# A change to a kernel

A Trainium2 kernel in raw Bass. Each change is traced through the code before it is run; then its result is given, and at the end why.

## The inputs

From the reference program:

~~~python
D_MODEL = 1024
BATCH = 1
SEQ = 256
DEPTH = 1
F32 = jnp.float32
RMS_EPS = 1e-6
N_ATTN_HEADS = 8
ATTN_HEAD_DIM = 64
ATTN_W = N_ATTN_HEADS * ATTN_HEAD_DIM
IDX_HEADS = 16
IDX_DIM = 32
IDX_Q = IDX_HEADS * IDX_DIM
TOPK_MAX = 256
Q_BLOCK = 64
N_BUCKETS = 32
MAX_DISTANCE = 128
RWKV_HEADS = 8
RWKV_HEAD = 64
RWKV_W = RWKV_HEADS * RWKV_HEAD
DECAY_LORA = 64
ICLR_LORA = 64
GATE_LORA = 128
RWKV_IN = 3 * RWKV_W + DECAY_LORA + ICLR_LORA + GATE_LORA
GN_EPS = 64e-5
RWKV_START = 3 * ATTN_W + IDX_Q + IDX_DIM + IDX_HEADS
N_IN = RWKV_START + RWKV_IN + 2 * D_MODEL
IN_SPLITS = (ATTN_W, 2 * ATTN_W, 3 * ATTN_W, 3 * ATTN_W + IDX_Q,
             3 * ATTN_W + IDX_Q + IDX_DIM, RWKV_START,
             RWKV_START + RWKV_IN, RWKV_START + RWKV_IN + D_MODEL)
RWKV_SPLITS = (RWKV_W, 2 * RWKV_W, 3 * RWKV_W, 3 * RWKV_W + DECAY_LORA,
               3 * RWKV_W + DECAY_LORA + ICLR_LORA)
N_EXPERTS = 64
N_GROUPS = 8
TOPK_GROUPS = 4
MOE_TOPK = 8
EXPERT_FF = 256
def setup_inputs(seed=0):
    out = dict(first_inputs(seed))
    for name, value in second_inputs(seed + 1).items():
        if name != "x":
            out[name + "_2"] = value
    return out
def setup_inputs(seed=0):
    import zlib
    import numpy as np
    out = dict(_drawn_inputs(seed))
    spreads = {}
    factors = {'k_k': 5.738,
     'k_a': 5.149,
     'lnx_g': 5.054,
     'lnx_b': 5.701,
     'ev_norm_2': 2.919,
     'diff_lq1_2': 8.0,
     'diff_subln_2': 5.138,
     'mla_g_cq_2': 8.0,
     'mla_g_ckv_2': 8.0,
     'od_norm_2': 6.136,
     'xa_norm_2': 8.0,
     'xa_mem_norm_2': 8.0,
     'final_norm_2': 2.819}
    for name, (base, spread) in spreads.items():
        noise = np.random.default_rng([zlib.crc32(name.encode()), seed]).standard_normal(out[name].shape)
        drawn = base * np.exp(spread * noise) if base else spread * noise
        out[name] = jnp.asarray(drawn.astype(out[name].dtype))
    for name, factor in factors.items():
        out[name] = (out[name] * factor).astype(out[name].dtype)
    return out
~~~

## The kernel

This version passes the check below. Parts that the changes do not touch are left out, as marked.

~~~python
import math
from contextlib import ExitStack
import numpy as np
import concourse.bass as bass
from concourse import mybir
F32 = mybir.dt.float32
FR = mybir.dt.float32r
I32 = mybir.dt.int32
ACT = mybir.ActivationFunctionType
ALU = mybir.AluOpType
AX = mybir.AxisListType
P = 128
S = 256
TT = S // P
D = 1024
DC = D // P
DH = 64
QH = 8
# ... lines 19 to 21 left out
C = 64
NC = S // C
NE = 64
FF = 256
EC = FF // P
CAP = 64
NOVF = (S * 8 - 1) // CAP
NBLK = NE + NOVF
GRP = 8
RING = 8
# ... lines 32 to 37 left out
COLS = (("tshift_mu", 14), ("decay_w0", 4), ("iclr_a0", 4), ("k_k", 4), ("k_a", 4), ("r_k", 4),
        ("lnx_g", 4), ("lnx_b", 4), ("diff_subln_2", 1), ("mla_g_cq_2", 2), ("mla_g_ckv_2", 1))
COL = {}
_at = 0
for _name, _rows in COLS:
    COL[_name] = _at
    _at += _rows
NCOL = _at
# ... lines 46 to 68 left out
    pair = np.stack([(s[:, None] < s[None, :]), (s[:, None] <= s[None, :])], 1)
# ... lines 70 to 81 left out
    bucket = np.where(dist < 16, dist, np.minimum(large, 31))
# ... lines 83 to 92 left out
class Stage:
# ... lines 94 to 105 left out
    def sbuf(self, name, shape, dtype=F32):
        return self.ctx.enter_context(self.nc.sbuf_tensor(f"{self.name}_{name}", shape, dtype))
    def sem(self, name):
        sem = self.ctx.enter_context(self.nc.semaphore(f"{self.name}_{name}"))
        self.sems.append(sem)
        return sem
    def block(self):
        return self.nc.Block()
class Chain:
    def __init__(self, eng, sem):
        self.eng, self.sem, self.n = eng, sem, 0
    def step(self, ins):
        self.n += 1
        ins.then_inc(self.sem, 1)
        self.eng.wait_ge(self.sem, self.n)
        return ins
class Weights:
    def __init__(self, nc, ctx):
        self.slots = ctx.enter_context(nc.sbuf_tensor("weight_ring", [P, RING, SLOT], F32))
        self.landed = [ctx.enter_context(nc.semaphore(f"weights_landed_{i}")) for i in range(RING)]
        self.filled = ctx.enter_context(nc.semaphore("banks_filled"))
        self.n_filled = 0
        self.done_at = {}
        self.items = []
        self.index = {}
        self.issued = 0
        self.chosen = self.chosen_ready = None
        self.chosen_seen = False
    def plan(self, stage, key, source, chunks, cols):
        self.index[key] = len(self.items)
        self.items.append((stage, source, chunks, cols))
    def view(self, key):
        n = self.index[key]
        _, _, chunks, cols = self.items[n]
        return self.slots[:, n % RING, 0:chunks * cols].rearrange("p (c n) -> p c n", c=chunks)
    def arrived(self, pe, key):
        n = self.index[key]
        pe.wait_ge(self.landed[n % RING], 16 * (n // RING + 1))
    def load(self, sp, n):
        _, source, chunks, cols = self.items[n]
        if n >= RING:
            sp.wait_ge(self.filled, self.done_at[n - RING])
        dst = self.slots[:, n % RING, 0:chunks * cols].rearrange("p (c n) -> p c n", c=chunks)
# ... lines 149 to 157 left out
        else:
            sp.dma_start(dst, source).then_inc(self.landed[n % RING], 16)
class Hybrid:
    def __init__(self, nc, dram, out):
        self.nc, self.dram, self.out = nc, dram, out
        self.ctx = ExitStack()
        self.layer, self.scan, self.mixing = ExitStack(), ExitStack(), ExitStack()
        self.psum = self.ctx.enter_context(nc.psum_tensor("psum", [P, 8, 512], F32))
        self.w = Weights(nc, self.ctx)
        self.fetched = [self.ctx.enter_context(nc.semaphore(f"rows_{i}_fetched")) for i in range(8)]
        self.plan_weights()
    def keep(self, name, shape, within=None, side="left"):
        t = (within or self.ctx).enter_context(self.nc.sbuf_tensor(name, shape, F32, side=side))
        return t
    def plan_weights(self):
        d, w = self.dram, self.w
        def wide(stage, name, src, rows_by_chunk, c0, ncols, step=None):
            rows = src.shape[0]
            nk = rows // P
            step = step or SLOT // nk
            how = "(c p) n -> p c n" if rows_by_chunk else "(p c) n -> p c n"
            for i in range(0, ncols, step):
# ... lines 180 to 188 stand in the diff
        wide("z", "w_v", z, False, W_V, 512)
        wide("z", "w_iq", z, False, W_IQ, 512)
        wide("dsa", "w_ga", z, False, W_GA, D)
        wide("dsa", "w_gr", z, False, W_GR, D)
        wide("mix", "w_attn_br", d["w_attn_br"][0], True, 0, D)
        wide("mix", "w_rwkv_br", d["w_rwkv_br"][0], True, 0, D)
        wide("out", "w_out", d["w_out"][0], True, 0, D)
        wide("router", "router_w", d["router_w"][0], False, 0, NE)
# ... lines 197 to 225 left out
    def weight_loads(self, block, name):
# ... lines 227 to 233 left out
        def _(sp):
            w = self.w
            while w.issued < len(w.items) and (w.issued < RING or w.items[w.issued - RING][0] in done):
                w.load(sp, w.issued)
                w.issued += 1
    finished = frozenset()
    def products(self, name, units):
# ... lines 241 to 247 left out
        operand = units[-1].get("operand")
# ... lines 249 to 252 left out
        with Stage(nc, name) as st:
# ... lines 254 to 290 left out
            with nc.Block() as block:
# ... lines 292 to 314 left out
                def drains(eng, who):
                    chain = Chain(eng, steps[who])
                    upto = splits(eng, who)
                    if first_split < len(items):
                        for i, (a, b) in enumerate(parts):
                            if who == "act":
                                nc.scalar.activation(oh[:, a:b], operand[:, a:b], ACT.Copy).then_inc(op_high, 1)
                            else:
                                eng.wait_ge(op_high, i + 1)
# ... lines 324 to 326 left out
                    for i, u in enumerate(units):
                        upto(u["item"] + 1)
                        if u["engine"] == who:
                            eng.wait_ge(filled, base + i + 1)
                            if u["order"] > 1:
                                eng.wait_ge(drained[who], u["order"] - 1)
                            u["drain"](eng, self.psum[:, i % BANKS, :], chain).then_inc(drained[who], 1)
                @block.scalar
                def _(act):
                    drains(act, "act")
# ... lines 337 to 344 stand in the diff
        self.ident = K("identity", [P, P])
        self.blockones = K("head_block_ones", [P, P])
# ... lines 347 to 439 stand in the diff
            g = st.sbuf("gain", [P, D])
            y = st.sbuf("normed", [P, TT, D]) if normed is None else normed
            done = tokens if tokens is not None else y
            stat = st.sbuf("stat", [P, 8])
            landed, stored = st.sem("gain_landed"), st.sem("stored")
            half_sum, summed, rooted, ready, turned = (st.sem(s) for s in ("half_summed", "summed", "rooted", "ready", "turned"))
            drained, steps = {"act": st.sem("drained_by_act"), "dve": st.sem("drained_by_dve")}, st.sem("dve_steps")
            with nc.Block() as block:
                self.weight_loads(block, name)
                def drain(eng, who, copy):
                    for b in range(0 if who == "dve" else 1, 4, 2):
                        eng.wait_ge(turned, b + 1)
                        copy(dst[:, 2 * b:2 * b + 2, :],
                             self.psum[:, b, :].rearrange("p (c s) -> p c s", c=2)).then_inc(drained[who], 1)
                    eng.wait_ge(drained[who], 2)
                @block.scalar
                def _(act):
                    act.dma_start(g[:], gain_dram.partition_broadcast(P)).then_inc(landed, 16)
                    nc.scalar.activation(y[:, 1, :], x[:, 1, :], ACT.Square, accum_out=stat[:, 1:2]).then_inc(half_sum, 1)
                    nc.scalar.activation(stat[:, 7:8], self.ident[:, 0:1], ACT.Sqrt)
                    act.wait_ge(summed, 1)
                    nc.scalar.activation(stat[:, 2:4], stat[:, 0:2], ACT.Sqrt).then_inc(rooted, 1)
# ... lines 462 to 504 left out
        nc, ps = self.nc, self.psum
# ... lines 506 to 524 left out
                def _(act):
                    act.dma_start(g[:], gain_dram.rearrange("(p c) -> p c", p=P)).then_inc(landed, 16)
                    nc.scalar.activation(sq[:, 1, :], x[:, 1, :], ACT.Square, accum_out=stat[:, 1:2]).then_inc(half_sum, 1)
                    nc.scalar.activation(stat[:, 7:8], self.ident[:, 0:1], ACT.Sqrt)
                    act.wait_ge(summed, 1)
                    nc.scalar.activation(stat[:, 2:4], stat[:, 0:2], ACT.Sqrt).then_inc(rooted, 1)
# ... lines 531 to 551 left out
    def to_features(self, key, item_chunks, actT, nk, m0, dst, engine, first=True, last=True, func=None, cols=P):
        nc = self.nc
        def mms(bank, wv, xT):
            return [(bank[0:cols, j * S:(j + 1) * S],
                     [(wv[:, k, m * cols:(m + 1) * cols], xT[:, k, :]) for k in range(nk)])
                    for j, m in enumerate(m0)]
        def drain(eng, bank, chain):
            src = bank[0:cols, 0:len(m0) * S].rearrange("p (c s) -> p c s", c=len(m0))
            if engine == "act":
                return nc.scalar.activation(dst, src, func or ACT.Copy)
            return nc.vector.tensor_copy(dst, src)
        return dict(key=key, operand=actT, mms=mms, engine=engine, drain=drain, first=first, last=last)
    def to_tokens(self, key, actT, nk, c0, ncols, dst, engine, first=True, last=True):
        nc = self.nc
        def mms(bank, wv, xT):
            return [(bank[:, t * 256:t * 256 + ncols],
                     [(xT[:, k, t * P:(t + 1) * P], wv[:, k, c0:c0 + ncols]) for k in range(nk)])
                    for t in range(TT)]
        def drain(eng, bank, chain):
            src = bank.rearrange("p (t n) -> p t n", t=TT)[:, :, 0:ncols]
            if engine == "act":
                return nc.scalar.activation(dst, src, ACT.Copy)
            return nc.vector.tensor_copy(dst, src)
        return dict(key=key, operand=actT, mms=mms, engine=engine, drain=drain, first=first, last=last)
# ... lines 576 to 587 left out
        u.append(dict(key=("w_ikw", 0), mms=mms_ik, engine="dve", drain=drain_ik, last=False))
        u.append(self.to_tokens(("w_ikw", 0), self.hT, DC, ID, IH, self.iw[:, :, :], "dve", first=False))
        for nm, dst in (("w_q", self.qT), ("w_k", self.kT)):
# ... lines 591 to 597 left out
    def rwkv(self):
        nc = self.nc
        with ExitStack() as keep, ExitStack() as projected:
# ... lines 601 to 604 left out
            def T(name, shape):
                return keep.enter_context(nc.sbuf_tensor("rw_" + name, shape, F32))
            SC = [P, 4, S]
            gate, bonus, A, R, V, yT = (T(n, SC) for n in ("gate", "bonus", "A", "R", "V", "yT"))
            BK = T("BK", [P, 2, 4, S])
            B, K = BK[:, 0], BK[:, 1]
# ... lines 611 to 616 stand in the diff
                src = (A, B, K, R)[i]
                return odd[:, (0, 2, 3, 1)[i], h // 2, t0:t1] if h % 2 else src[0:DH, h // 2, t0:t1]
            self.rwkv_chunks(half, B, K, V, BK, odd, pall, gate, bonus, yT)
    def rwkv_prepare(self, z, gate, bonus, A, B, K, R, V, odd, pend, pall):
        nc, col = self.nc, self.column
        SC = [P, 4, S]
        with Stage(nc, "rwprep") as st:
            decay, iclr = st.sbuf("sig_decay", SC), st.sbuf("iclr", SC)
            cum, t1 = st.sbuf("cum", SC), st.sbuf("t1", SC)
# ... lines 626 to 637 stand in the diff
                        dst = z[:, c, 1:S + 1]
                        last = v.scalar_tensor_tensor(out=dst, in0=t1[:, c % 4, :], scalar=col("tshift_mu", c),
# ... lines 640 to 646 left out
                    dve.wait_ge(act_go, 2)
# ... lines 648 to 654 left out
                    dve.wait_ge(act_go, 3)
# ... lines 656 to 660 left out
                        last = v.scalar_tensor_tensor(out=t1[:, c, :], in0=z[:, c, 1:S + 1], scalar=col("r_k", c),
                                                      in1=K[:, c, :], op0=ALU.mult, op1=ALU.mult)
                        last.then_inc(to_pe, 1) if c == 3 else ch.step(last)
                    dve.wait_ge(act_go, 6)
# ... lines 665 to 677 left out
                def _(pe):
                    ps = self.psum
                    def lora(lo, hi, w0, src_chunk, b0, src=None):
                        for m in range(4):
                            rhs = z[lo:hi, src_chunk, 1:S + 1]
                            mm = nc.tensor.matmul(ps[:, b0 + m // 2, (m % 2) * S:(m % 2 + 1) * S],
# ... lines 684 to 689 stand in the diff
                    lora(0, P, 1024, 13, 4)
                    pe.wait_ge(to_pe, 1)
                    for c in range(4):
# ... lines 693 to 703 stand in the diff
                    chs = 0
                    act.wait_ge(dve_go, 1)
# ... lines 706 to 708 left out
                    for m in range(4):
                        i1 = a.activation(decay[:, m, :], self.psum[:, m // 2, (m % 2) * S:(m % 2 + 1) * S],
                                          ACT.Sigmoid, bias=col("decay_w0", m))
                    i1.then_inc(act_go, 1)
# ... lines 713 to 716 left out
                    i1.then_inc(act_go, 1)
                    act.wait_ge(pe_go, 3)
                    for b in range(2):
                        a.activation(gate[:, 2 * b:2 * b + 2, :],
                                     self.psum[:, 4 + b, :].rearrange("p (c s) -> p c s", c=2), ACT.Copy)
                    act.wait_ge(pe_go, 4)
                    for b in range(2):
                        i1 = a.activation(t1[:, 2 * b:2 * b + 2, :],
                                          self.psum[:, 6 + b, :].rearrange("p (c s) -> p c s", c=2), ACT.Sqrt)
                    i1.then_inc(act_go, 1)
                    act.wait_ge(dve_go, 2)
# ... lines 728 to 738 stand in the diff
        with Stage(nc, "rwchunk") as st:
            tok, pairs = st.sbuf("tokens", [P, 3, 2, W]), st.sbuf("pairs", [P, 3, 2, W])
# ... lines 741 to 743 left out
            ps = self.psum
            filled, act_done, steps = st.sem("filled"), st.sem("act_done"), st.sem("dve_steps")
# ... lines 746 to 753 left out
            order, count = [], {"act": 0, "dve": 0}
# ... lines 755 to 777 left out
                def _(act):
                    for j, (kind, i, q) in enumerate(jobs):
                        if kind != "pair":
                            act.wait_ge(filled, j + 1)
                            dst = tok[:, i, q, :] if kind == "tok" else LT[:, q, i * 512:(i + 1) * 512]
                            nc.scalar.activation(dst, ps[:, j % 8, :], ACT.Copy).then_inc(act_done, 1)
# ... lines 784 to 877 left out
            with Stage(nc, "rwseq") as s2:
# ... lines 879 to 883 left out
                with nc.Block() as block:
# ... lines 885 to 948 left out
                    def _(act):
                        for n in range(NC):
# ... lines 951 to 953 left out
                            nc.scalar.activation(Y[:, n % 2, :], ps[0:C, 3 + 4 * (n % 2), :], ACT.Copy).then_inc(act_d, 1)
                            act.wait_ge(act_d, n + 1)
                            yv = Y[:, n % 2, :].rearrange("p (c two s) -> p c two s", two=2, s=C)
                            act.dma_start(yT[0:DH, :, n * C:(n + 1) * C], yv[:, :, 0, :]).then_inc(moved[n % 2], 16)
# ... lines 958 to 965 stand in the diff
                pe2, dve2, act2, st2 = s2.sem("pe2"), s2.sem("dve2"), s2.sem("act2"), s2.sem("steps2")
                @block.tensor
                def _(pe):
                    for c in range(4):
# ... lines 970 to 980 stand in the diff
                    dve.wait_ge(pe2, 1)
                    for b in range(2):
# ... lines 983 to 986 left out
                    v.tensor_tensor(sq[:], yT[:], yT[:], ALU.mult).then_inc(dve2, 1)
# ... lines 988 to 998 left out
                    ch.step(v.tensor_tensor(yT[:], yT[:], bonus[:], ALU.add))
# ... lines 1000 to 1007 stand in the diff
        with Stage(nc, name) as st:
# ... lines 1009 to 1012 left out
            scored, maxed, exped, normed, turned, copied, valued, stored = (st.sem(x) for x in (
                "scored", "maxed", "exped", "normed", "turned", "copied", "valued", "stored"))
            steps = st.sem("dve_steps")
# ... lines 1016 to 1062 left out
                                    ch.step(v.scalar_tensor_tensor(out=dst, in0=src, scalar=scale, in1=units[i]["bias"],
                                                                   op0=ALU.mult, op1=ALU.add))
# ... lines 1065 to 1103 left out
        nc, ps = self.nc, self.psum
        L = lambda n, s: self.keep(n, s, self.mixing)
        self.attnT = L("attn_out", [P, 4, S])
        rows = nc.dram_tensor("bias_rows", [QH, 2 * S], F32).ap()
# ... lines 1108 to 1206 left out
        units = []
# ... lines 1208 to 1213 left out
                        def drain(eng, bank, chain, m=m, gate=gate, key=key):
                            b = bank.rearrange("p (c s) -> p c s", c=2)
                            t = tmp[:].rearrange("p (c s) -> p c s", c=2)
                            if key == "w_attn_br":
                                return nc.vector.tensor_tensor(self.hT[:, m:m + 2, :], b, gate[:, m:m + 2, :], ALU.mult)
                            chain.step(nc.vector.tensor_tensor(t, b, gate[:, m:m + 2, :], ALU.mult))
                            return nc.vector.tensor_tensor(self.hT[:, m:m + 2, :], self.hT[:, m:m + 2, :], t, ALU.add)
# ... lines 1221 to 1225 left out
    def residual(self, name, key, srcT, nk, c0, gate=None):
# ... lines 1227 to 1243 left out
    def moe(self):
        nc, ps, w, d = self.nc, self.psum, self.w, self.dram
        NG, EG = 8, NE // 8
        with Stage(nc, "moe") as st:
# ... lines 1248 to 1310 left out
            with nc.Block() as block:
# ... lines 1312 to 1576 left out
                def _(pool):
# ... lines 1578 to 1580 left out
                    for n in range(16):
# ... lines 1582 to 1584 left out
                        pool.indirect_dma_start(self.fetch_buffer(xg, n), None, rows,
                                                bass.IndirectOffsetOnAxis(ap=row[:, t, k:k + 1], axis=0)).then_inc(fetched[n % 8], 16)
    def fetch_buffer(self, xg, n):
        return xg[:].rearrange("p b c n -> p (b c n)")[:, n % 8 * D:(n % 8 + 1) * D]
    def first_row(self, s):
# ... lines 1590 to 1605 stand in the diff
        self.mixing.close()
        self.moe()
    def mod_row(self, i):
        return self.mod[:, i * D:(i + 1) * D]
    def unit(self, key, groups, dst, src_view, engine, first=True, last=True, scale=None, func=None):
        nc = self.nc
        def drain(eng, bank, chain):
            if engine == "act":
                return nc.scalar.activation(dst, src_view(bank), func or ACT.Copy, scale=scale or 1.0)
            if scale is not None:
                return nc.vector.tensor_scalar(dst, src_view(bank), scale, None, ALU.mult)
            return nc.vector.tensor_copy(dst, src_view(bank))
        return dict(key=key, mms=lambda bank, wv, _: groups(bank, wv), engine=engine, drain=drain, first=first, last=last)
# ... lines 1619 to 1627 left out
    def inverse_root(self, dve, ch, act_sem, wait_at, ms, root, tmp):
        v = self.nc.vector
        dve.wait_ge(act_sem, wait_at)
        ch.step(v.reciprocal(root, root))
        ch.step(v.tensor_tensor(tmp, root, root, ALU.mult))
        ch.step(v.tensor_tensor(tmp, tmp, ms, ALU.mult))
        ch.step(v.tensor_scalar(tmp, tmp, -0.5, 1.5, ALU.mult, ALU.add))
        ch.step(v.tensor_tensor(root, root, tmp, ALU.mult))
    def even_mixer(self):
        nc, ps, d = self.nc, self.psum, self.dram
# ... lines 1638 to 1650 left out
                def _(act):
                    loads = [(chunk[:], d["c_chunk"]), (dist[:], d["c_dist"]), (rope[:], d["c_rope"]),
                             (self.mem[:], d["mem_2"][0].rearrange("(t p) n -> p t n", p=P))]
                    for i, name in enumerate(("diff_lq1_2", "diff_lk1_2", "diff_lq2_2", "diff_lk2_2")):
                        loads.append((lv[:, i, :], d[name][0].partition_broadcast(P)))
                    for dst, src in loads:
                        act.dma_start(dst, src).then_inc(early, 16)
# ... lines 1658 to 1677 left out
                    def _(act):
                        act.wait_ge(summed, 1)
                        nc.scalar.activation(lam[:, 2:4], lam[:, 0:2], ACT.Exp).then_inc(rooted, 1)
                        nc.scalar.activation(stat[:, 1, :], stat[:, 0, :], ACT.Sqrt).then_inc(rooted, 1)
# ... lines 1682 to 1760 left out
                    def _(pe):
                        for t in range(TT):
                            pe.wait_ge(r3, t + 1)
                            for h in range(4):
                                o = (h % 2) * S + t * P
                                mm = nc.tensor.transpose(ps[0:DH, h // 2, o:o + P], out[:, t, h, :], self.ident[:, :])
                        mm.then_inc(t3, 1)
# ... lines 1768 to 1783 left out
                steps, summed, rooted, ready, turned = (st.sem(x) for x in ("steps", "summed", "rooted", "ready", "turned"))
# ... lines 1785 to 1788 left out
                    def _(act):
                        act.wait_ge(summed, 1)
                        nc.scalar.activation(stat[:, 1, :], stat[:, 0, :], ACT.Sqrt).then_inc(rooted, 1)
# ... lines 1792 to 1804 left out
                    def _(pe):
                        pe.wait_ge(ready, 1)
                        for h in range(4):
                            for t in range(TT):
                                o = (h % 2) * S + t * P
                                mm = nc.tensor.transpose(ps[:, h // 2, o:o + P], od[:, t, h * P:(h + 1) * P], self.ident[:, :])
                        mm.then_inc(turned, 1)
# ... lines 1812 to 1823 left out
        nc, ps = self.nc, self.psum
# ... lines 1825 to 1971 left out
    def mlp(self, i):
        nc, ps, w = self.nc, self.psum, self.w
        NG = 16
        with Stage(nc, f"mlps{i}") as st:
# ... lines 1976 to 1980 left out
                def drain(eng, bank, chain, g=g):
                    h = hid[:, 2 * g:2 * g + 2, :]
                    chain.step(nc.scalar.activation(h, bank.rearrange("p (c s) -> p c s", c=2), ACT.Relu))
                    return nc.scalar.activation(h, h, ACT.Square)
# ... lines 1985 to 1994 left out
            with nc.Block() as block:
                self.weight_loads(block, f"mlpd{i}")
                @block.tensor
                def _(pe):
                    for g in range(NG):
                        key, b = (("mlp_w2", i), g), g % 2
                        if g == 0:
                            w.arrived(pe, key)
                            steps = [(hid[:, 0:2, :], w.view(key))]
                        else:
                            pe.wait_ge(low_made, 2 * g)
                            steps = [(hh[:, b], wh[:, b]), (hh[:, b], wl[:, b]), (hl[:, b], wh[:, b])]
                        for t in range(TT):
                            for c in range(2):
                                for s, (a, x) in enumerate(steps):
                                    for half in range(2):
                                        mm = nc.tensor.matmul(ps[:, 2 * t + half, :], a[:, c, t * P:(t + 1) * P],
                                                              x[:, c, half * 512:(half + 1) * 512], start=(g == 0 and c == 0),
                                                              stop=(g == NG - 1 and c == 1 and s == len(steps) - 1),
                                                              skip_group_check=True)
                        mm.then_inc(w.filled, 1)
                @block.scalar
                def _(act):
                    for g in range(1, NG):
                        w.arrived(act, (("mlp_w2", i), g))
                        if g >= 3:
                            act.wait_ge(w.filled, base + g - 1)
                        nc.scalar.activation(wh[:, g % 2], w.view((("mlp_w2", i), g)), ACT.Copy).then_inc(high_made, 1)
                        nc.scalar.activation(hh[:, g % 2], hid[:, 2 * g:2 * g + 2, :], ACT.Copy).then_inc(high_made, 1)
                @block.vector
                def _(dve):
# ... lines 2026 to 2033 left out
                    dve.wait_ge(w.filled, base + NG)
                    for t in range(TT):
                        for half in range(2):
                            x = self.x[:, t, half * 512:(half + 1) * 512]
                            nc.vector.tensor_tensor(x, x, ps[:, 2 * t + half, :], ALU.add).then_inc(added, 1)
# ... lines 2039 to 2045 stand in the diff
        self.mem = self.keep("memory", [P, TT, D])
# ... lines 2047 to 2058 left out
def kernel(**inputs):
# ... lines 2060 to 2062 left out
    arrays, dram = {}, {}
    for name, a in list(inputs.items()) + list(shape_constants().items()):
        a = np.ascontiguousarray(a)
        arrays[f"in_{name}"] = a
        dram[name] = nc.dram_tensor(f"in_{name}", a.shape, mybir.dt.from_np(a.dtype), kind="ExternalInput").ap()
# ... lines 2068 to 2071 left out
~~~

## The check

Each version is built for the chip and then run in the instruction-level simulator with its race detector on. The run must end, and the outputs must be finite and agree with the reference within bounds. A version can fail by a data race, a semaphore race, a deadlock, NaN or inf, wrong values, a read of memory that it has not written, or a refusal by the build. The simulator fills memory that was never written with NaN and refuses most reads of bytes that still belong to an earlier tile.

## Change 1, to the kernel above

~~~diff
--- before.py
+++ after.py
@@ -180,9 +180,13 @@
                 n = min(step, ncols - i)
                 w.plan(stage, (name, i // step), src.rearrange(how, p=P)[:, :, c0 + i:c0 + i + n], nk, n)
         z = d["w_in"][0]
-        wide("mod1", "mod1", d["ada_w"][0], False, 0, 2 * D)
+        ada = d["ada_w"][0].rearrange("(p c) n -> p c n", p=P)
+        for k in range(DC):
+            w.plan("mod1", ("mod1", k), ada[:, k:k + 1, 0:2 * D], 1, 2 * D)
         wide("zr", "w_zr", z, False, W_ZR, 1792)
-        wide("mod2", "mod2", d["ada_w"][0], False, 2 * D, 4 * D)
+        for k in range(2 * DC):
+            c0 = 2 * D * (1 + k // DC)
+            w.plan("mod2", ("mod2", k), ada[:, k % DC:k % DC + 1, c0:c0 + 2 * D], 1, 2 * D)
         wide("z", "w_ikw", z, False, W_IK, 48)
         wide("z", "w_q", z, False, W_Q, 512)
         wide("z", "w_k", z, False, W_K, 512)
@@ -337,8 +341,8 @@
                 @block.vector
                 def _(dve):
                     drains(dve, "dve")
-    def load_constants(self):
-        nc, d = self.nc, self.dram
+    def start(self):
+        nc, d, w, ps = self.nc, self.dram, self.w, self.psum
         K = self.keep
         self.x = K("x_tokens", [P, TT, D])
         self.hT = K("h_features", [P, DC, S])
@@ -347,93 +351,158 @@
         self.causal = K("causal_mask", [P, TT, S])
         self.strict = K("strict_mask", [P, TT, S])
         self.col = K("channel_columns", [P, NCOL])
-        self.wsmall = K("lora_weights", [P, 3 * 512], self.scan, "right")
-        self.c1 = K("c_silu", [P, DC])
         self.relb = K("rel_bias", [32, QH])
         self.bucket = K("bucket_onehot", [32, 2 * S])
         self.count = K("counting", [P, NE + 1])
         self.rbias = K("router_bias", [P, NE])
         self.rwT = K("rwkv_out", [P, 4, S], self.layer)
+        self.wsmall = K("lora_weights", [P, 3 * 512], self.scan, "right")
         self.levels = K("level_masks", [P, 6, P], self.scan, "right")
         self.pair = K("pair_masks", [P, 2, C], self.scan, "right")
         self.restart = K("chunk_restart", [P, S], self.scan, "right")
+        self.c32 = K("c_repeated", [P, DC, 32], self.scan, "right")
+        self.brow = K("modulation_bias", [12, 512], self.scan, "right")
+        self.pick = K("bias_choice", [12, 12, 32], self.scan, "right")
         self.later_landed = self.ctx.enter_context(nc.semaphore("later_constants_landed"))
-        with Stage(nc, "const") as st:
+        with Stage(nc, "start") as st:
             rows = st.sbuf("param_rows", [NCOL, P])
-            landed = st.sem("landed")
-            turned = st.sem("turned")
-            silu = st.sem("silu_done")
-            loads = [
-                (self.c1[:], d["c"][0].rearrange("(p c) -> p c", p=P)),
-                (self.ident[:], d["c_ident"]),
-            ]
+            c1, gain = st.sbuf("c_silu", [P, DC]), st.sbuf("gain", [P, DC])
+            stat, sq = st.sbuf("stat", [P, 8]), st.sbuf("square", [P, TT, D])
+            diag, factor = st.sbuf("diagonal", [P, TT, P]), st.sbuf("factor", [P, S])
+            m4, cols = st.sbuf("modulation_rows", [P, 512]), st.sbuf("modulation_columns", [P, 2, DC])
+            (c_landed, ident_landed, x_landed, gain_landed, bias_landed, strict_landed, rows_landed) = (st.sem(x) for x in (
+                "c_landed", "identity_landed", "x_landed", "gain_landed", "bias_landed", "strict_landed", "rows_landed"))
+            (silu, repeated, x_turned, rows_turned, rows_copied, half_sum, summed, rooted, diag_made, spread, m4_made, cols_turned, cols_made,
+             steps, normed, act_done) = (st.sem(x) for x in (
+                 "silu_done", "c_repeated", "x_turned", "rows_turned", "rows_copied", "half_summed", "summed", "rooted", "diagonal_made",
+                 "factors_spread", "modulation_rows_made", "columns_turned", "columns_made", "dve_steps", "normed", "features_by_act"))
             later = [
-                (self.x[:], d["x"][0].rearrange("(t p) n -> p t n", p=P)), (self.blockones[:], d["c_blockones"]),
-                (self.causal[:], d["c_causal"]), (self.strict[:], d["c_strict"]),
-                (self.levels[:], d["c_levels"]), (self.pair[:], d["c_pair"]), (self.restart[:], d["c_restart"]),
-                (self.relb[:], d["rel_bias"]), (self.bucket[:], d["c_bucket"]),
-                (self.rbias[:], d["router_bias"][0].partition_broadcast(P)), (self.count[:], d["c_count"]),
                 (self.wsmall[0:DH, 0:512], d["decay_up"][0]),
                 (self.wsmall[DH:P, 512:1024], d["iclr_up"][0]),
                 (self.wsmall[:, 1024:1536], d["gate_up"][0]),
+                (self.blockones[:], d["c_blockones"]), (self.restart[:], d["c_restart"]),
+                (self.levels[:], d["c_levels"]), (self.pair[:], d["c_pair"]), (self.causal[:], d["c_causal"]),
+                (self.relb[:], d["rel_bias"]), (self.bucket[:], d["c_bucket"]),
+                (self.rbias[:], d["router_bias"][0].partition_broadcast(P)), (self.count[:], d["c_count"]),
             ]
-            for name, n in COLS:
-                src = d[name]
-                src = src[0] if name != "r_k" else src[0].rearrange("h e -> (h e)")
-                loads.append((rows[COL[name]:COL[name] + n, :], src.rearrange("(r p) -> r p", p=P)))
             self.n_later = len(later)
+            ones = self.strict[:, 0, P:S]
+            base = w.n_filled
+            for k in range(DC):
+                w.done_at[w.index[("mod1", k)]] = base + k + 1
+            w.n_filled = base + DC
             with nc.Block() as block:
-                self.weight_loads(block, "const")
+                self.weight_loads(block, "mod1")
                 @block.scalar
                 def _(act):
-                    for dst, src in loads:
-                        act.dma_start(dst, src).then_inc(landed, 16)
+                    act.dma_start(c1[:], d["c"][0].rearrange("(p c) -> p c", p=P)).then_inc(c_landed, 16)
+                    act.dma_start(self.ident[:], d["c_ident"]).then_inc(ident_landed, 16)
+                    for t in range(TT):
+                        act.dma_start(self.x[:, t, :], d["x"][0, t * P:(t + 1) * P, :]).then_inc(x_landed, 16)
+                    act.dma_start(self.brow[:], d["ada_b"][0].rearrange("(j n) -> j n", n=512)).then_inc(bias_landed, 16)
+                    act.wait_ge(c_landed, 16)
+                    nc.scalar.activation(c1[:], c1[:], ACT.Silu).then_inc(silu, 1)
+                    act.dma_start(self.strict[:], d["c_strict"]).then_inc(strict_landed, 16)
+                    act.dma_start(gain[:], d["norm1_g"][0].rearrange("(p c) -> p c", p=P)).then_inc(gain_landed, 16)
+                    act.wait_ge(x_landed, 16 * TT)
+                    nc.scalar.activation(sq[:, 1, :], self.x[:, 1, :], ACT.Square, accum_out=stat[:, 1:2]).then_inc(half_sum, 1)
+                    act.wait_ge(ident_landed, 16)
+                    nc.scalar.activation(stat[:, 7:8], self.ident[:, 0:1], ACT.Sqrt)
+                    act.wait_ge(summed, 1)
+                    nc.scalar.activation(stat[:, 2:4], stat[:, 0:2], ACT.Sqrt).then_inc(rooted, 1)
+                    for name, n in COLS:
+                        src = d[name]
+                        src = src[0] if name != "r_k" else src[0].rearrange("h e -> (h e)")
+                        act.dma_start(rows[COL[name]:COL[name] + n, :], src.rearrange("(r p) -> r p", p=P)).then_inc(rows_landed, 16)
                     for dst, src in later:
                         act.dma_start(dst, src).then_inc(self.later_landed, 16)
-                    act.wait_ge(landed, 16 * len(loads))
-                    nc.scalar.activation(self.c1[:], self.c1[:], ACT.Silu).then_inc(silu, 1)
-                    act.wait_ge(silu, 1)
+                    act.wait_ge(cols_made, 1)
+                    act.wait_ge(normed, 4)
+                    for c in range(4, DC):
+                        nc.scalar.activation(self.hT[:, c, :], self.hT[:, c, :], ACT.Identity, bias=cols[:, 0, c:c + 1],
+                                             scale=cols[:, 1, c:c + 1]).then_inc(act_done, 1)
+                    act.wait_ge(act_done, 4)
                 @block.tensor
                 def _(pe):
-                    pe.wait_ge(landed, 16 * len(loads))
-                    nc.tensor.transpose(self.psum[:, 0, 0:NCOL], rows[:, :], self.ident[0:NCOL, 0:NCOL]).then_inc(turned, 1)
+                    pe.wait_ge(ident_landed, 16)
+                    pe.wait_ge(x_landed, 16 * TT)
+                    for c in range(DC):
+                        for t in range(TT):
+                            o = (c % 2) * S + t * P
+                            mm = nc.tensor.transpose(ps[:, c // 2, o:o + P], self.x[:, t, bass.DynSlice(c, P, DC)], self.ident[:, :])
+                    mm.then_inc(x_turned, 1)
+                    pe.wait_ge(repeated, 2)
+                    for k in range(DC):
+                        self.matvec(pe, ("mod1", k), 4, k)
+                        if k == 4:
+                            pe.wait_ge(diag_made, TT)
+                            pe.wait_ge(strict_landed, 16)
+                            nc.tensor.matmul(ps[:, 5, 0:S], ones, diag[:].rearrange("p t q -> p (t q)"), start=True,
+                                             stop=True).then_inc(spread, 1)
+                    pe.wait_ge(m4_made, 1)
+                    for v in range(2):
+                        for half in range(2):
+                            j = 2 * v + half
+                            for c in range(DC):
+                                mm = nc.tensor.matmul(ps[half * DH:(half + 1) * DH, 6, v * DC + c:v * DC + c + 1],
+                                                      m4[:, bass.DynSlice(c, DH, DC)], self.ident[:, 32 * j:32 * j + 1],
+                                                      start=True, stop=True)
+                    mm.then_inc(cols_turned, 1)
+                    pe.wait_ge(rows_landed, 16 * len(COLS))
+                    nc.tensor.transpose(ps[:, 7, 0:NCOL], rows[:, :], self.ident[0:NCOL, 0:NCOL]).then_inc(rows_turned, 1)
                 @block.vector
                 def _(dve):
-                    dve.wait_ge(turned, 1)
-                    nc.vector.tensor_copy(self.col[:], self.psum[:, 0, 0:NCOL]).then_inc(turned, 1)
-                    dve.wait_ge(turned, 2)
-    def await_constants(self):
-        with self.nc.Block() as block:
-            @block.scalar
-            def _(act):
-                act.wait_ge(self.later_landed, 16 * self.n_later)
+                    v, ch = nc.vector, Chain(dve, steps)
+                    dve.wait_ge(ident_landed, 16)
+                    v.tensor_copy(self.pick[:], self.ident[0:12, 0:12].unsqueeze(2).to_broadcast([12, 12, 32])).then_inc(repeated, 1)
+                    dve.wait_ge(silu, 1)
+                    v.tensor_copy(self.c32[:], c1[:].unsqueeze(2).to_broadcast([P, DC, 32])).then_inc(repeated, 1)
+                    dve.wait_ge(x_landed, 16 * TT)
+                    ch.step(v.tensor_tensor_reduce(out=sq[:, 0, :], in0=self.x[:, 0, :], in1=self.x[:, 0, :], scale=1.0, scalar=0.0,
+                                                   op0=ALU.mult, op1=ALU.add, accum_out=stat[:, 0:1]))
+                    dve.wait_ge(half_sum, 1)
+                    v.tensor_scalar(stat[:, 0:2], stat[:, 0:2], 1.0 / D, 1e-6, ALU.mult, ALU.add).then_inc(summed, 1)
+                    dve.wait_ge(summed, 1)
+                    self.inverse_root(dve, ch, rooted, 1, stat[:, 0:2], stat[:, 2:4], stat[:, 4:6])
+                    for t in range(TT):
+                        v.tensor_scalar(diag[:, t, :], self.ident[:], stat[:, 2 + t:3 + t], None, ALU.mult).then_inc(diag_made, 1)
+                    dve.wait_ge(spread, 1)
+                    ch.step(v.tensor_copy(factor[:], ps[:, 5, 0:S]))
+                    dve.wait_ge(x_turned, 1)
+                    for b in range(4):
+                        v.tensor_tensor(self.hT[:, 2 * b:2 * b + 2, :], ps[:, b, :].rearrange("p (c s) -> p c s", c=2),
+                                        factor[:].unsqueeze(1).to_broadcast([P, 2, S]), ALU.mult).then_inc(normed, 1)
+                    dve.wait_ge(normed, 4)
+                    dve.wait_ge(w.filled, base + DC)
+                    v.tensor_copy(m4[:], ps[:, 4, :]).then_inc(m4_made, 1)
+                    dve.wait_ge(gain_landed, 16)
+                    dve.wait_ge(cols_turned, 1)
+                    ch.step(v.tensor_copy(cols[:].rearrange("p v c -> p (v c)"), ps[:, 6, 0:2 * DC]))
+                    v.scalar_tensor_tensor(out=cols[:, 1, :], in0=cols[:, 1, :], scalar=1.0, in1=gain[:], op0=ALU.add,
+                                           op1=ALU.mult).then_inc(cols_made, 1)
+                    dve.wait_ge(cols_made, 1)
+                    for c in range(4):
+                        ch.step(v.tensor_scalar(self.hT[:, c, :], self.hT[:, c, :], cols[:, 1, c:c + 1], cols[:, 0, c:c + 1],
+                                                ALU.mult, ALU.add))
+                    dve.wait_ge(rows_turned, 1)
+                    v.tensor_copy(self.col[:], ps[:, 7, 0:NCOL]).then_inc(rows_copied, 1)
+                    dve.wait_ge(rows_copied, 1)
+    def matvec(self, pe, key, bank, k):
+        nc, w = self.nc, self.w
+        w.arrived(pe, key)
+        wv = w.view(key)
+        for j in range(4):
+            mm = nc.tensor.matmul(self.psum[32 * j:32 * j + 32, bank, :], self.c32[:, k, :], wv[:, 0, j * 512:(j + 1) * 512],
+                                  start=(k == 0), stop=False, skip_group_check=True)
+        if k == DC - 1:
+            part = 0 if key[0] == "mod1" else 1 + key[1] // DC
+            for j in range(4):
+                mm = nc.tensor.matmul(self.psum[32 * j:32 * j + 32, bank, :], self.pick[:, 4 * part + j, :], self.brow[:, :],
+                                      start=False, stop=True, skip_group_check=True)
+        mm.then_inc(w.filled, 1)
     def column(self, name, i=0, p0=0, p1=P):
         at = COL[name] + i
         return self.col[p0:p1, at:at + 1]
-    def modulation(self, name, mod, c0, ncols):
-        nc = self.nc
-        with Stage(nc, name + "c") as st:
-            cb = st.sbuf("c_repeated", [P, DC, P])
-            made, landed = st.sem("made"), st.sem("bias_landed")
-            with nc.Block() as block:
-                @block.scalar
-                def _(act):
-                    act.dma_start(mod[:], self.dram["ada_b"][0, c0:c0 + ncols].partition_broadcast(P)).then_inc(landed, 16)
-                @block.vector
-                def _(dve):
-                    nc.vector.tensor_copy(cb[:], self.c1[:].unsqueeze(2).to_broadcast([P, DC, P])).then_inc(made, 1)
-                    dve.wait_ge(made, 1)
-            units = []
-            for i in range(ncols // 256):
-                def mms(bank, wv, c):
-                    return [(bank[:, 0:256], [(c[:, k, :], wv[:, k, :]) for k in range(DC)])]
-                def drain(eng, bank, chain, i=i):
-                    m = mod[:, i * 256:(i + 1) * 256]
-                    if i == 0:
-                        eng.wait_ge(landed, 16)
-                    return nc.vector.tensor_tensor(m, bank[:, 0:256], m, ALU.add)
-                units.append(dict(key=(name, i), operand=cb, mms=mms, engine="dve", drain=drain))
-            self.products(name, units)
     def norm(self, name, x, dst, gain_dram, modulate=None, out_dram=None, tokens=None, normed=None):
         nc = self.nc
         with Stage(nc, name) as st:
@@ -611,6 +680,7 @@
             odd = T("odd_heads", [DH, 4, 4, S])
             pend = T("chunk_decay", [P, 4, NC])
             pall = T("chunk_decay_heads", [DH, 4, 2, NC])
+            self.mod_rows = T("modulation_rows", [P, 2, 512])
             self.rwkv_prepare(z, gate, bonus, A, B, K, R, V, odd, pend, pall)
             projected.close()
             def half(i, h, t0, t1):
@@ -626,12 +696,18 @@
             pp, pprev, pinv = st.sbuf("p", SC), st.sbuf("pprev", SC), st.sbuf("pinv", SC)
             steps, act_go, dve_go, pe_go = st.sem("dve_steps"), st.sem("act_to_dve"), st.sem("dve_to_act"), st.sem("pe_done")
             to_pe, act_steps, moved = st.sem("to_pe"), st.sem("act_steps"), st.sem("odd_moved")
+            w, base = self.w, self.w.n_filled
+            for k in range(2 * DC):
+                w.done_at[w.index[("mod2", k)]] = base + k + 1
+            w.n_filled = base + 2 * DC
+            rows_copied = st.sem("modulation_rows_copied")
             with nc.Block() as block:
-                self.weight_loads(block, "rwprep")
+                self.weight_loads(block, "mod2")
                 @block.vector
                 def _(dve):
                     ch = Chain(dve, steps)
                     v = nc.vector
+                    dve.wait_ge(self.later_landed, 16 * self.n_later)
                     ch.step(v.memset(z[:, :, 0:1], 0.0))
                     for c in (12, 13, 0, 1, 2, 3, 4, 5, 6, 7, 8, 9, 10, 11):
                         ch.step(v.tensor_tensor(t1[:, c % 4, :], z[:, c, 0:S], z[:, c, 1:S + 1], ALU.subtract))
@@ -684,6 +760,7 @@
                                                   self.wsmall[lo:hi, w0 + m * P:w0 + (m + 1) * P], rhs,
                                                   start=True, stop=True)
                         mm.then_inc(pe_go, 1)
+                    pe.wait_ge(self.later_landed, 16 * self.n_later)
                     pe.wait_ge(act_steps, 2)
                     lora(0, DH, 0, 12, 0)
                     lora(DH, P, 512, 12, 2)
@@ -693,11 +770,17 @@
                         mm = nc.tensor.matmul(ps[:, 6 + c // 2, (c % 2) * S:(c % 2 + 1) * S], self.blockones[:, :],
                                               t1[:, c, :], start=True, stop=True)
                     mm.then_inc(pe_go, 1)
+                    pe.wait_ge(act_go, 1)
+                    for k in range(DC):
+                        self.matvec(pe, ("mod2", k), 0, k)
                     pe.wait_ge(to_pe, 2)
+                    pe.wait_ge(act_go, 3)
                     for c in range(4):
                         mm = nc.tensor.matmul(ps[:, 6 + c // 2, (c % 2) * S:(c % 2 + 1) * S], self.blockones[:, :],
                                               t1[:, c, :], start=True, stop=True)
                     mm.then_inc(pe_go, 1)
+                    for k in range(DC):
+                        self.matvec(pe, ("mod2", DC + k), 1, k)
                 @block.scalar
                 def _(act):
                     a = nc.scalar
@@ -728,11 +811,16 @@
                     a.activation(pprev[:], decay[:], ACT.Exp, scale=-DECAY).then_inc(act_go, 1)
                     a.activation(pinv[:], cum[:], ACT.Exp, scale=DECAY).then_inc(act_go, 1)
                     a.activation(pp[:], cum[:], ACT.Exp, scale=-DECAY).then_inc(act_go, 1)
+                    act.wait_ge(w.filled, base + DC)
+                    a.activation(self.mod_rows[:, 0, :], self.psum[:, 0, :], ACT.Copy).then_inc(rows_copied, 1)
                     act.wait_ge(dve_go, 3)
                     for i, src in enumerate((A, R, B, K)):
                         act.dma_start(odd[:, i, :, :], src[DH:P, :, :]).then_inc(moved, 16)
                     act.dma_start(pall[:, :, 1, :], pend[DH:P, :, :]).then_inc(moved, 16)
+                    act.wait_ge(w.filled, base + 2 * DC)
+                    a.activation(self.mod_rows[:, 1, :], self.psum[:, 1, :], ACT.Copy).then_inc(rows_copied, 1)
                     act.wait_ge(moved, 80)
+                    act.wait_ge(rows_copied, 2)
     def rwkv_chunks(self, half, B, K, V, BK, odd, pall, gate, bonus, yT):
         nc = self.nc
         W = QH * DH
@@ -958,8 +1046,12 @@
                             act.dma_start(yT[DH:P, :, n * C:(n + 1) * C], yv[:, :, 1, :]).then_inc(moved[n % 2], 16)
                         act.wait_ge(moved[0], 16 * NC)
                         act.wait_ge(moved[1], 16 * NC)
+        self.scan.close()
+        self.mod = self.keep("modulation_2", [P, 4 * D], self.layer, "right")
         with Stage(nc, "rwgn") as s2:
             mean, sq = s2.sbuf("mean", [P, 4, S]), s2.sbuf("sq", [P, 4, S])
+            choose = s2.sbuf("row_choice", [P, 4, P])
+            chosen, widened, kept = s2.sem("choice_made"), s2.sem("rows_widened"), s2.sem("rows_kept")
             ps = self.psum
             with nc.Block() as block:
                 self.weight_loads(block, "rwnorm")
@@ -970,11 +1062,21 @@
                         mm = nc.tensor.matmul(ps[:, c // 2, (c % 2) * S:(c % 2 + 1) * S], self.blockones[:, :], yT[:, c, :],
                                               start=True, stop=True)
                     mm.then_inc(pe2, 1)
+                    def widen(i):
+                        if i >= 4:
+                            pe.wait_ge(kept, i - 3)
+                        nc.tensor.matmul(ps[:, 4 + i % 4, :], choose[:, i % 4, :], self.mod_rows[:, i // 4, :], start=True,
+                                         stop=True).then_inc(widened, 1)
+                    pe.wait_ge(chosen, 1)
+                    for i in range(4):
+                        widen(i)
                     pe.wait_ge(dve2, 1)
                     for c in range(4):
                         mm = nc.tensor.matmul(ps[:, 2 + c // 2, (c % 2) * S:(c % 2 + 1) * S], self.blockones[:, :], sq[:, c, :],
                                               start=True, stop=True)
                     mm.then_inc(pe2, 1)
+                    for i in range(4, 8):
+                        widen(i)
                 @block.vector
                 def _(dve):
                     v, ch = nc.vector, Chain(dve, st2)
@@ -1000,8 +1102,18 @@
                     ch.step(v.tensor_tensor(self.rwT[:], yT[:], gate[:], ALU.mult))
                 @block.scalar
                 def _(act):
+                    nc.scalar.activation(choose[:], self.ident[:, 0:P:32].unsqueeze(2).to_broadcast([P, 4, P]),
+                                         ACT.Copy).then_inc(chosen, 1)
+                    def keep_row(i):
+                        act.wait_ge(widened, i + 1)
+                        nc.scalar.activation(self.mod[:, i * 512:(i + 1) * 512], ps[:, 4 + i % 4, :], ACT.Copy).then_inc(kept, 1)
+                    for i in range(4):
+                        keep_row(i)
                     act.wait_ge(dve2, 2)
                     nc.scalar.activation(mean[:], mean[:], ACT.Sqrt).then_inc(act2, 1)
+                    for i in range(4, 8):
+                        keep_row(i)
+                    act.wait_ge(kept, 8)
     def attend(self, name, units, scale, ns=1, neg_lam=None):
         nc, ps = self.nc, self.psum
         n = len(units)
@@ -1590,16 +1702,7 @@
         kind, i = BLOCKS[s]
         return CAP * i if kind == "base" else CAP * (NE + i)
     def hybrid_layer(self):
-        d = self.dram
-        with ExitStack() as m1:
-            mod1 = m1.enter_context(self.nc.sbuf_tensor("modulation_1", [P, 2 * D], F32))
-            self.modulation("mod1", mod1, 0, 2 * D)
-            self.await_constants()
-            self.norm("norm1", self.x, self.hT, d["norm1_g"][0], modulate=(mod1[:, 0:D], mod1[:, D:2 * D]))
         self.rwkv()
-        self.scan.close()
-        self.mod = self.keep("modulation_2", [P, 4 * D], self.layer)
-        self.modulation("mod2", self.mod, 2 * D, 4 * D)
         self.project_z()
         self.sparse_attention()
         self.mix_and_project()
@@ -2039,7 +2142,7 @@
                     dve.wait_ge(added, 4)
     def run(self):
         nc, d = self.nc, self.dram
-        self.load_constants()
+        self.start()
         self.hybrid_layer()
         self.layer.close()
         self.norm("final_g", self.x, None, d["final_g"], tokens=self.x)
~~~

### Trace

1. The diff in order.
 - plan_weights: `mod1` becomes 8 items of [P, 1, 2048] and `mod2` becomes 16.
 - `load_constants` becomes `start`. It adds `c32`, `brow`, `pick` and the stage "start" with seven DMA semaphores and sixteen others, and uses banks 0-7. It computes modulation 1 and norm 1 directly into `hT`.
 - `await_constants` and `modulation` go; `matvec` comes.
 - rwkv gains `mod_rows`. rwprep gains `later_landed` waits, two matvec runs into banks 0 and 1, and ACT copies.
 - rwgn closes `scan`, keeps `mod` on the right, and widens rows through banks 4-7.
 - `hybrid_layer` and `run` drop the old calls.

2. Weight items. One item is 1 x 2048 columns per partition. The old `wide` step was `SLOT // nk`, and the old mod units read `wv[:, k, :]` against 256 columns with nk = 8, so SLOT is 2048 and the new item fits. `done_at` for ("mod1", k) is base + k + 1, and `matvec` ends each k with `mm.then_inc(w.filled, 1)`, so k = 0 gives 1, k = 4 gives 5 and k = 7 gives 8. For k = 7 the last `mm` is the bias product, still one increment. Plan order is mod1, zr, mod2, z, the order of the blocks. This closes.

3. Values of matvec. For j = 0..3 the output is partitions 32j..32j+31 of one bank, each in its own quadrant. `start=(k == 0)` clears bits per bank and written quadrant, as the Trainium skill's PSUM page says, so the four groups do not clear each other. The bias product uses `pick[:, 4*part+j, :]`, 1 on row 4*part+j. `brow` has 12 rows of 512, which is 6*D. Part is 0 for mod1, 1 for mod2 keys 0..7, 2 for keys 8..15. Rows 0-3, 4-7 and 8-11 match the column offsets 0, 2048 and 4096.

4. Who fills the operands of matvec before the first read? `c32` and `pick` each increment `repeated`, and PE has `pe.wait_ge(repeated, 2)`. `pick` reads the identity after `ident_landed`; `c32` reads `c1` after `silu`. `wv` is covered by `w.arrived`. `brow` is written by `act.dma_start(self.brow[:], ...).then_inc(bias_landed, 16)`. The search for a wait on `bias_landed` goes to the next step.

5. PE waits in `start`, in order: `ident_landed` 16, `x_landed` 32, `repeated` 2, `w.arrived` per k, `diag_made` 2 and `strict_landed` 16 at k = 4, `m4_made` 1, `rows_landed`. DVE waits: `ident_landed`, `silu`, `x_landed`, `half_sum`, `summed`, `rooted`, its chain, `spread`, `x_turned`, `normed`, `w.filled`, `gain_landed`, `cols_turned`, `cols_made`, `rows_turned`, `rows_copied`. ACT waits: `c_landed`, `x_landed`, `ident_landed`, `summed`, `cols_made`, `normed`, `act_done`. None names `bias_landed`, and `matvec` has none either. At k = 7, PE reads `self.brow[:, :]` as the moving operand.

6. Could another wait cover `brow` indirectly? The two x DMAs are issued before `brow`, so `x_landed` at 32 says nothing of it. `strict` is issued after `brow` on the same ACT queue, and PE waits for it at k = 4. The Trainium skill's DMA page states that completion is not FIFO per issuing engine, and that two DMAs through one engine are not ordered without the completion semaphore. The `brow` destination has 12 partitions, so it uses at most 12 engines, while the strict mask has 128 and uses 16. The same page does call the semaphore increment a strongly ordered write, landing after earlier writes of that SDMA engine. That is a physical ordering inside an engine, and the page's rule for a dependent access remains the first DMA's own completion semaphore. The eight weight items come from SP on other semaphores. No semaphore on which PE waits is incremented by the `brow` transfer. No wait on `bias_landed` orders the write of `brow` before its read by four matmuls.

7. The rest of `start`, x side. Transposes put chunk c in bank c // 2, offset (c % 2)*256 + t*128; the last is bank 3, 384..511. DVE reads banks 0-3 after `x_turned`, while PE is in banks 4-5. Bank 5 is read after `spread`, bank 4 after `w.filled` base + 8. Bank 6 gets 16 columns: `m4[:, DynSlice(c, 64, 8)]` against identity column 32j gives feature 8p + c at partition p, agreeing with the gain's `(p c)` and with the x slices. DVE reads it after `cols_turned`. Bank 7 is read after `rows_turned`. No bank is shared by two engines at once.

8. ACT and DVE on `hT`: DVE writes all chunks and increments `normed` to 4. ACT then modulates chunks 4-7 and DVE chunks 0-3, each after `cols_made`. Both end with waits. `stat[:, 1:2]` from ACT is awaited by `half_sum`, and `stat[:, 2:4]` by `inverse_root`'s wait on `rooted`.

9. rwprep. The first matvec run into bank 0 follows `act_go` 1, given after the decay sigmoids that read banks 0 and 1. The second goes to bank 1. ACT copies bank 0 after base + 8, when PE has moved away from it, and bank 1 after base + 16. The later constants are awaited by DVE and by PE before wsmall and blockones are used. `brow` is read again here, still with no semaphore of its own, though long after issue.

10. rwgn. Widening i = 0..3 uses banks 4-7; i = 4 waits `kept` 1 and i = 7 waits `kept` 4, so each bank was copied first. `choose` column j is identity column 32j repeated, selecting row 32j of `mod_rows`; i // 4 selects the half. `mod` is taken on the right after `scan` is closed, when its last readers are done. ACT's final `kept` 8 closes it.

11. Weighing. The bank reuse, the shared `filled` counts and the row arithmetic all hold. The one fault is `brow`: `bias_landed` is incremented and never awaited, and the first use is in the very first block of the kernel. In timing the small DMA likely lands long before k = 7, so a NaN read is less likely than the race report, which does not depend on timing. The forecast is a data race on `modulation_bias` between the ACT-queue DMA and the PE bias matmul. The remaining doubt is whether the later strict transfer on the same queue is counted as ordering it.

Verdict before the run: it fails with a data race (chance of passing: 10 in 100).

### Result

The version failed with a semaphore race.

~~~text
SemaphoreRace: Pool (I-298) clears semaphore 122:start_bias_landed from 16 to 0 but is not ordered after these increments of it, which may then land after it:
  Activation (I-82) (incremented it to 16)
~~~

## Trying a fix

Step 5 found it. Activation's `brow` transfer raises `start_bias_landed` to 16, no engine awaits it, and Pool's clear I-298 stays unordered. PE must wait for 16 before the bias products at k = 7; that orders both the read and the clear. Other printed new semaphores are awaited.

~~~diff
--- before.py
+++ after.py
@@ -438,4 +438,5 @@
                             pe.wait_ge(diag_made, TT)
                             pe.wait_ge(strict_landed, 16)
+                            pe.wait_ge(bias_landed, 16)
                             nc.tensor.matmul(ps[:, 5, 0:S], ones, diag[:].rearrange("p t q -> p (t q)"), start=True,
                                              stop=True).then_inc(spread, 1)
~~~

PE passes the wait at k = 4, before `matvec` reads `brow` at k = 7, and the block's end then orders Pool's clear after the transfer. The transfer is issued before every wait on Activation's queue, so no cycle of waits arises, and no count or space total changes. The later read in rwprep is covered too. What remains is a second fault in rwprep or rwgn, which the early failure could have hidden. Chance of passing: 77 in 100.

The patched version passed the check.

The pass confirms the missing wait as the fault; the patched version was not run on a chip. The wait cures it, ordering the read and the clear, and gives up no part of the change. "PE must wait for 16" is too strong. A wait on DVE before it raises `diag_made`, which PE awaits at k = 4, would also serve.

## Why change 1 failed

The rule comes from the message: a clear of a semaphore must be ordered after every earlier increment of it. The clear is likely the one made when `Stage` gives its semaphores back; its body is left out. Before the change `modulation` kept the rule with `eng.wait_ge(landed, 16)` in its first drain.

On a chip such an omission can be a hazard. The Trainium skill's DMA page says that only the full increment shows that the data has landed, and that completion is not FIFO per issuing engine. Unless another wait covers the transfer, a late transfer would give wrong modulation rows, and a late increment would follow the clear. Whether a chip meets that window was not run; the transfer is small and is issued early.

The trace in hindsight. Step 11 went wrong in the class. It looked only at the data, and never asked what becomes of a stage semaphore when its stage ends. The printed `sem` helper keeps each one with `self.sems.append(sem)`, which points to a clear at the end, and no wait ordered this increment before that clear.

Step 6 weighed the later `strict` transfer, which PE awaits. The strongly ordered increments that it cites may make that wait cover `brow` on a chip. The detector did not count it so for the increment: PE passes that wait before the block ends, and the message still reports the increment as unordered before the clear. Why no data race was reported first, the message does not say. Step 11 named the doubt about `strict` and still forecast a data race.

Step 10 closed the use of `mod` on the right without a space sum. The patched version keeps that placement and passes, so nothing failed there.

To carry over. When a change moves loads onto a semaphore each, list for every one the wait for its full count, and see that it is ordered before both the first read and the clear. One with an increment that nothing orders before the stage's clear is a semaphore race there, as well as a possible data race on the loaded tile.
